# A change to a kernel

A Trainium2 kernel in Tile for eight cores. Each change is traced through the code before it is run; then its result is given, and at the end why.

## The inputs

From the reference program:

~~~python
D_MODEL = 1024
BATCH = 1
SEQ = 256
DEPTH = 2
CHUNK = 64
Q_BLOCK = 128
SPARSE_Q_BLOCK = 64
TOKEN_BLOCK = 128
D_MIX = D_MODEL
DIFF_WIDTH = D_MIX // 2
DSA_WIDTH = D_MIX - DIFF_WIDTH
DIFF_HEAD_DIM = 64
DIFF_V_DIM = 2 * DIFF_HEAD_DIM
DIFF_HEADS = DIFF_WIDTH // DIFF_V_DIM
DSA_HEAD_DIM = 64
DSA_HEADS = DSA_WIDTH // DSA_HEAD_DIM
IDX_HEADS = 4
IDX_DIM = 64
IDX_TOPK_MAX = 256
DIFF_QK_COLS = DIFF_HEADS * 2 * DIFF_HEAD_DIM
DIFF_V_COLS = DIFF_HEADS * DIFF_V_DIM
DSA_COLS = DSA_HEADS * DSA_HEAD_DIM
IDX_Q_COLS = IDX_HEADS * IDX_DIM
IN_WIDTHS = (DIFF_QK_COLS, DIFF_QK_COLS, DIFF_V_COLS, DSA_COLS, DSA_COLS, DSA_COLS, IDX_Q_COLS, IDX_DIM, IDX_HEADS)
V_SEGMENTS = (2, 5)
IN_COLS = sum(IN_WIDTHS)
PEER_HEADS = 8
PEER_N_KEYS = 128
PEER_N_EXPERTS = PEER_N_KEYS * PEER_N_KEYS
PEER_QUERY_DIM = 256
PEER_HALF_DIM = PEER_QUERY_DIM // 2
PEER_TOPK = 16
PLE_DIM = 256
LN_EPS = 1e-5
DEEPNORM_ALPHA = (2 * DEPTH) ** 0.25
DEEPNORM_BETA = (8 * DEPTH) ** -0.25
~~~

The reference program's inputs, by name, type and shape, before any split over the cores:

~~~text
x: bfloat16 [1, 256, 1024]
p: bfloat16 [2, 1, 256, 256]
ln_in_g: bfloat16 [1024]
ln_in_b: bfloat16 [1024]
w_in: bfloat16 [2, 1024, 3396]
w_out: bfloat16 [2, 1024, 1024]
diff_lambda: bfloat16 [2, 4, 64]
diff_subln_g: bfloat16 [2, 128]
ln1_g: bfloat16 [2, 1024]
ln1_b: bfloat16 [2, 1024]
peer_wq: bfloat16 [2, 1024, 2048]
peer_subkeys: bfloat16 [2, 8, 2, 128, 128]
peer_u: bfloat16 [2, 16384, 1024]
peer_v: bfloat16 [2, 16384, 1024]
ple_wg: bfloat16 [2, 1024, 1024]
ple_bg: bfloat16 [2, 1024]
ple_wp: bfloat16 [2, 256, 1024]
ln2_g: bfloat16 [2, 1024]
ln2_b: bfloat16 [2, 1024]
~~~

## The kernel

This version passes the check below. Parts that the changes do not touch are left out, as marked.

~~~python
import math
from concourse import mybir
import concourse.bass as bass
from concourse.masks import make_identity
BF = mybir.dt.bfloat16
F32 = mybir.dt.float32
U32 = mybir.dt.uint32
ALU = mybir.AluOpType
ACT = mybir.ActivationFunctionType
AX = mybir.AxisListType
RG = [list(range(8))]
ALL8 = ("core_a", "core_b", "hbm")
# ... lines 13 to 26 left out
        "peer_wq": (None, None, ALL8),
        "peer_subkeys": (None, ALL8, None, None, None),
        "peer_u": (None, ALL8, None),
        "peer_v": (None, ALL8, None),
    }
def kernel(tc, ins, outs):
# ... lines 33 to 39 stand in the diff
        with tc.manual_schedule(engines={E.PE, E.DVE, E.Activation, E.SP, E.Pool}):
            _body(tc, nc, ins, outs[0], pid, cp, wp, sp, ap, psA, psT, psB)
def _body(tc, nc, ins, out, pid, cp, wp, sp, ap, psA, psT, psB):
    grp = pid // 2
    half = pid % 2
    V, S, P, T = nc.vector, nc.scalar, nc.gpsimd, nc.tensor
    SYNC = mybir.DependencyInfo(mybir.DependencyClass.Sync, mybir.DependencyReason.DATA)
    def after(load, inst):
        tc.add_manual_dep(load.ins, inst.ins.name, SYNC, reason="paced load")
    xs = ap.tile([32, 1024], BF, name="xs", tag="ln_st")
    nc.sync.dma_start(out=xs[:], in_=ins["x"][0])
    S.preload_act_table_set("natural_log_exp_and_others")
    vrow0 = cp.tile([16, 128], BF, name="vrow0")
    for i, nm in enumerate(("ln_in_g", "ln_in_b")):
        S.dma_start(out=vrow0[i * 8:i * 8 + 8, :], in_=ins[nm].rearrange("(k p) -> k p", p=128))
    voff = {nm: i * 16 for i, nm in enumerate(("ln1_g", "ln1_b", "ln2_g", "ln2_b"))}
    voff["sub"] = 64
    queue = []
    W = {}
    def bulk(tile, dst, src, paced):
        d = nc.sync.dma_start(out=dst, in_=src)
        if paced is not None:
            after(d, paced)
    def feed(n, paced=None):
        for _ in range(n):
            if queue:
                queue.pop(0)(paced)
    def lazy(key, mk):
        if key not in W:
            W[key] = mk()
        return W[key]
    def q_w(l):
        src = ins["w_in"][l]
        def mk():
            return wp.tile([128, 8, 1092], BF, name="w_in_sb", tag="w")
        def idx(paced):
            t = lazy(("w", l), mk)
            bulk(t, t[:, :, 768:1092], src[:, 3072:3396].rearrange("(k p) c -> p k c", p=128), paced)
        queue.append(idx)
        for s in (0, 1, 3, 4, 2, 5):
            def seg(paced, s=s):
                t = lazy(("w", l), mk)
                bulk(t, t[:, :, s * 128:(s + 1) * 128],
                     src[:, bass.ds(grp * 128 + s * 512, 128)].rearrange("(k p) c -> p k c", p=128), paced)
            queue.append(seg)
    def q_mat(key, name, l, tag):
        src = ins[name][l].rearrange("(k p) c -> p k c", p=128)
        for k in range(8):
            def one(paced, k=k):
                t = lazy((key, l), lambda: wp.tile([128, 8, 1024], BF, name=key + "_sb", tag=tag))
                bulk(t, t[:, k, :], src[:, k, :], paced)
            queue.append(one)
    def q_wq(l):
        src = ins["peer_wq"][l].rearrange("(k p) c -> p k c", p=128)
        for k in range(2):
            def one(paced, k=k):
                t = lazy(("wq", l), lambda: wp.tile([128, 8, 256], BF, name="wq_sb"))
                bulk(t, t[:, k * 4:k * 4 + 4, :], src[:, k * 4:k * 4 + 4, :], paced)
            queue.append(one)
    def q_wp(l):
        src = ins["ple_wp"][l].rearrange("(k p) c -> p k c", p=128)
        def one(paced):
            t = lazy(("wp", l), lambda: wp.tile([128, 2, 1024], BF, name="wp_sb"))
            bulk(t, t[:], src, paced)
        queue.append(one)
    def q_v(l):
        src = ins["peer_v"][l].rearrange("(i j) d -> j i d", j=128)
        for i in range(16):
            def one(paced, i=i):
                t = lazy(("v", l), lambda: wp.tile([128, 16, 1024], BF, name="v_sb", tag="v"))
                bulk(t, t[:, i, :], src[:, i, :], paced)
            queue.append(one)
    uraw = {0: [], 1: []}
    def q_u(l, i0, i1):
        src = ins["peer_u"][l].rearrange("(i j) d -> j i d", j=128)
        for i in range(i0, i1):
            def one(paced, i=i):
                t = sp.tile([128, 1024], BF, name="u_raw")
                uraw[l].append(t)
                bulk(t, t[:], src[:, i, :], paced)
            queue.append(one)
    q_w(0)
    feed(1)
# ... lines 123 to 130 stand in the diff
    P.memset(tbias[:], -0.5 * FBASE / FRES)
    tab = cp.tile([128, 8, 4], F32, name="tab")
    for c in range(8):
        P.memset(tab[:, c, 0:1], float(128 * (c % 2)))
        P.memset(tab[:, c, 1:2], -(2.0 ** (-2 * (c // 2) - 2)))
        P.memset(tab[:, c, 2:3], float(c * 32))
        P.memset(tab[:, c, 3:4], float(c % 2))
# ... lines 138 to 144 stand in the diff
    mx = cp.tile([128, 8, 2, 32], BF, name="mx")
    P.memset(mx[:], 0.0)
    self_f = cp.tile([128, 2, 32], F32, name="self_f")
    P.iota(self_f[:], pattern=[[128, 2], [-1, 32]], base=0, channel_multiplier=1, allow_small_or_imprecise_dtypes=True)
    iotar = cp.tile([128, 128, 8], BF, name="iotar")
# ... lines 150 to 171 stand in the diff
    S.dma_start(out=vrow[64:66, :], in_=ins["diff_subln_g"][:, :])
    lamv = ap.tile([128, 512], BF, name="lamv", tag="gsd1")
    S.dma_start(out=lamv[:], in_=ins["diff_lambda"].rearrange("l a d -> (l a d)").unsqueeze(0).to_broadcast([128, 512]))
    skr = cp.tile([128, 4, 128], BF, name="skr")
    late_dma = []
    late_dma.append(S.dma_start(out=skr[:], in_=ins["peer_subkeys"].rearrange("l h c k d -> k (l h c) d")))
    prow = cp.tile([32, 2, 256], BF, name="prow")
# ... lines 179 to 194 stand in the diff
            n = cc.remote_dma_broadcast_einops(dst, src, remote_sem=recv, repeat=pat)
            cc.wait_inc(recv, n, acquire=[dst])
    def alltoall(dst, src, pat):
        with tc.collective(replica_groups=RG, shared_outs=[dst], sems=1) as cc:
            (recv,) = cc.sems
            n = cc.remote_dma_broadcast_einops(dst, src, remote_sem=recv, rearrange=pat)
            cc.wait_inc(recv, n, acquire=[dst])
    def send(cc, i, dst, src, buf):
        n = cc.remote_dma_broadcast_einops(dst, src, remote_sem=cc.sems[i], rearrange="R p S f -> S p R f")
        cc.wait_inc(cc.sems[i], n, acquire=[buf])
    def gather_h(hb, nm, tag):
        t = ap.tile([128, 8, 8, 32], BF, name=nm, tag=tag)
        allgather(t[:].rearrange("p r k t -> p r (k t)"), hb[:].rearrange("p k t -> p (k t)"), "R p f -> S p R f")
        return t
    for d in late_dma:
        after(d, hb_i)
    hT = gather_h(hb, "hT", "R1")
    q_u(0, 0, 5)
    q_mat("wo", "w_out", 0, "wo")
    q_u(0, 5, 11)
    q_wq(0)
    q_u(0, 11, 16)
    for i in (1, 2, 5):
        queue.insert(i, queue.pop({1: 5, 2: 6, 5: 7}[i]))
    feed(10, hb_i)
    V.tensor_copy(core[:], tab[:, bass.ds(pid, 1), :])
    c128h, cslope, ct0, chalf = (core[:, 0, i:i + 1] for i in range(4))
    def mk_wik(l):
        w = W[("w", l)]
        wik = ap.tile([128, 8, 128], BF, name="wik")
        W[("wik", l)] = wik
        V.tensor_copy(wik[:, :, 0:64], w[:, :, 1024:1088])
        V.tensor_copy(wik[:, :, 64:128], w[:, :, 1024:1088])
    mk_wik(0)
    ce = cp.tile([128, 1], F32, name="ce")
    V.memset(ce[0:64, :], 64.0)
    V.memset(ce[64:128, :], 128.0)
# ... lines 232 to 251 stand in the diff
    skT = cp.tile([128, 4, 128], BF, name="skT")
# ... lines 253 to 266 stand in the diff
        P.tensor_scalar(sel[:], self_f[:], ct0, None, op0=ALU.is_equal)
    late_pool()
    lscr = ap.tile([128, 64], F32, name="lscr", tag="osq")
    small = []
    def late_b():
# ... lines 272 to 274 left out
        S.activation(lexp[:], lsum[:], ACT.Exp)
        vps = psT.tile([128, 66], BF, name="tp")
        T.transpose(vps[:], vrow[:], ident[0:66, 0:66])
        small.append(lambda: V.tensor_copy(vec[:], vps[:]))
        for l in range(2):
            small.append(lambda l=l: V.tensor_sub(nlam[:, l:l + 1], lexp[:, l, 1:2], lexp[:, l, 0:1]))
            gs = vec[:, voff["sub"] + l:voff["sub"] + l + 1]
            small.append(lambda l=l, gs=gs: V.tensor_scalar(gsub[:, l:l + 1], gs, 1.0 - lam_init[l], None, op0=ALU.mult))
            small.append(lambda l=l: V.tensor_scalar_add(nlam[:, l:l + 1], nlam[:, l:l + 1], -lam_init[l]))
    def late_c():
        skp = psT.tile([128, 4, 128], BF, name="tp")
        for i in range(4):
            T.transpose(skp[:, i, :], skr[:, i, :], ident[:])
        S.copy(skT[:], skp[:])
        ptp = psT.tile([128, 4, 32], BF, name="tp")
        for l in range(2):
            for k in range(2):
                T.transpose(ptp[:, l * 2 + k, :], prow[:, l, k * 128:(k + 1) * 128], ident[0:32, 0:32])
        S.copy(pT[:], ptp[:])
# ... lines 294 to 331 stand in the diff
            for _ in range(n):
                T.matmul(ps[:], lhsT=ident[:], rhs=iotar[:, 0:64, :].rearrange("p a b -> p (a b)"), start=True, stop=True)
    UT = {}
    ucount = {0: 0, 1: 0}
    def units(l, n, eng):
        for _ in range(n):
            i = ucount[l]
            if i >= 16:
                return
            if l not in UT:
                UT[l] = wp.tile([128, 16, 8, 128], BF, name="UT", tag="UT")
            while not uraw[l]:
                feed(1)
            ucount[l] += 1
            u = uraw[l].pop(0)
            tp = psT.tile([128, 8, 128], BF, name="tp")
            for k in range(8):
                T.transpose(tp[:, k, :], u[:, k * 128:(k + 1) * 128], ident[:])
            if eng == "S":
                S.copy(UT[l][:, i], tp[:])
            else:
                V.tensor_copy(UT[l][:, i], tp[:])
    warm(6)
    for l in range(2):
        w = W[("w", l)]
        wik = W[("wik", l)]
        hq = ap.tile([128, 8, 128], BF, name="hq")
        V.tensor_copy(hq[:].rearrange("p k (r t) -> p r k t", r=4), hT[:, bass.ds(half * 4, 4)])
        hN = ap.tile([128, 8, 256], BF, name="hN", tag="R2")
        V.tensor_copy(hN[:].rearrange("p k (r t) -> p r k t", r=8), hT[:])
        def projT(c0, n, q, wt=None):
            ps = psA.tile([128, n], F32, name="mm")
            for k in range(8):
                lw = w[:, k, c0:c0 + 128] if wt is None else wt[:, k, :]
                T.matmul(ps[:], lhsT=lw, rhs=hq[:, k, :] if q else hT[:, :, k, :], start=(k == 0), stop=(k == 7))
# ... lines 367 to 369 left out
        S.copy(ikT[:], ikp[:])
        for a in range(2):
            ps = projT(768 + a * 128, 128, True)
            V.tensor_copy(qz[0:64, a * 2, :], ps[0:64, :])
            if a == 0:
                S.copy(qz[64:128, a * 2 + 1, :], ps[64:128, :])
            else:
                V.tensor_copy(qz[64:128, a * 2 + 1, :], ps[64:128, :])
        iwp = psA.tile([128, 4], F32, name="mm")
        for k in range(8):
            T.matmul(iwp[:], lhsT=hq[:, k, :], rhs=w[:, k, 1088:1092], start=(k == 0), stop=(k == 7))
        iw = ap.tile([128, 4], F32, name="iw")
        feed(4, V.tensor_copy(iw[:], iwp[:]))
        acc = ap.tile([128, 256], F32, name="iacc", tag="iacc")
        rls = []
        for a in range(2):
            dp = psB.tile([128, 2, 256], F32, name="pb")
            for b in range(2):
                T.matmul(dp[:, b, :], lhsT=qz[:, a * 2 + b, :], rhs=ikT[:], start=True, stop=True)
# ... lines 389 to 393 left out
        for a in range(2):
            for b in range(2):
                V.scalar_tensor_tensor(acc[:], rls[a][:, b, :], iw[:, a * 2 + b:a * 2 + b + 1], prev[:], op0=ALU.mult, op1=ALU.add)
# ... lines 397 to 406 left out
        ps = projT(0, 128, True)
        S.mul(qz[0:64, 4, :], ps[0:64, :], 0.125)
        S.mul(qz[64:128, 5, :], ps[64:128, :], 0.125)
        ps = projT(128, 256, False)
        dkT = ap.tile([128, 256], BF, name="dkT")
        S.copy(dkT[:], ps[:])
        if l == 0:
            late_b()
        units(l, 1, "S")
        dsp = psB.tile([128, 2, 256], F32, name="pb")
        for m in range(2):
            T.matmul(dsp[:, m, :], lhsT=qz[:, 4 + m, :], rhs=dkT[:], start=True, stop=False)
            T.matmul(dsp[:, m, :], lhsT=ident[:], rhs=biasd[:], start=False, stop=True)
        topk_max(0)
        topk_rep(0)
        feed(4, topk_max(1))
# ... lines 423 to 427 left out
        units(l, 1, "S")
        ps = projT(384, 128, True)
        S.mul(qz[0:64, 6, :], ps[0:64, :], 0.125)
        S.mul(qz[64:128, 7, :], ps[64:128, :], 0.125)
        ps = projT(512, 256, False)
        skTt = ap.tile([128, 256], BF, name="skTt")
        S.copy(skTt[:], ps[:])
        dpe = ap.tile([128, 2, 256], BF, name="dpe")
        dsm = ap.tile([128, 2], F32, name="dsm")
        for m in range(2):
            S.activation(dpe[:, m, :], dsp[:, m, :], ACT.Exp, bias=dmx[:, m:m + 1], accum_out=dsm[:, m:m + 1])
        units(l, 1, "S")
        vv = ap.tile([128, 2, 256], BF, name="vv")
        for tk in range(2):
            ps = psA.tile([128, 2, 128], F32, name="mm")
            for c, c0 in ((0, 256), (1, 640)):
                for k in range(8):
                    T.matmul(ps[:, c, :], lhsT=hN[:, k, tk * 128:(tk + 1) * 128], rhs=w[:, k, c0:c0 + 128], start=(k == 0), stop=(k == 7))
            S.copy(vv[:, tk, :], ps[:].rearrange("p a b -> p (a b)"))
# ... lines 447 to 454 left out
        S.mul(dp0[:], dpe[:, 0, :], drc[:, 0:1])
        feed(3, topk_max(4))
        topk_rep(4)
        dp1 = ap.tile([128, 256], BF, name="dp1")
        S.mul(dp1[:], dpe[:, 1, :], dc1[:, 0:1])
        topk_max(5)
        topk_rep(5)
        feed(2, topk_max(6))
# ... lines 463 to 466 left out
        for m in range(2):
            ssp = psB.tile([128, 256], F32, name="pb")
            T.matmul(ssp[:], lhsT=qz[:, 6 + m, :], rhs=skTt[:], start=True, stop=False)
            T.matmul(ssp[:], lhsT=ident[:], rhs=(biass if m == 0 else biasd)[:], start=False, stop=False)
            ssps.append(ssp)
        warm(2)
        tp = psA.tile([128, 2, 128], F32, name="mm")
        for k in range(2):
            for j, dpx in enumerate((dp0, dp1)):
                T.matmul(tp[:, k, :], lhsT=dpx[:, k * 128:(k + 1) * 128], rhs=ident[:], start=(j == 0), stop=(j == 1))
        wdT = ap.tile([128, 2, 128], BF, name="dfwT")
        S.copy(wdT[:], tp[:])
        ops = psA.tile([128, 128], F32, name="mm")
        for k in range(2):
            T.matmul(ops[:], lhsT=wdT[:, k, :], rhs=vv[:, k, 0:128], start=(k == 0), stop=(k == 1))
        osq = ap.tile([128, 128], F32, name="osq", tag="osq")
        oss = ap.tile([128, 1], F32, name="oss")
        S.activation(osq[:], ops[:], ACT.Square, accum_out=oss[:])
        olg = ap.tile([128, 1], F32, name="olg")
        S.activation(olg[:], oss[:], ACT.Ln, scale=1.0 / 128.0, bias=epst[:])
        orr = ap.tile([128, 1], F32, name="orr")
        S.activation(orr[:], olg[:], ACT.Exp, scale=-0.5)
        on = ap.tile([128, 128], BF, name="on")
        S.mul(on[:], ops[:], orr[:, 0:1])
        selm = ap.tile([128, 256], BF, name="selm")
        selm_i = V.tensor_scalar(selm[:], acc[:], -2e38, NEG, op0=ALU.is_gt, op1=ALU.mult)
        feed(1, selm_i)
# ... lines 494 to 497 left out
        spn = ap.tile([128, 2, 256], BF, name="spn")
        spT = ap.tile([128, 4, 128], BF, name="spT")
        for m in range(2):
            T.matmul(ssps[m][:], lhsT=ident[:], rhs=selm[:], start=False, stop=True)
        osp = psA.tile([128, 128], F32, name="mm")
# ... lines 503 to 513 stand in the diff
        for m in range(2):
            tp = psA.tile([128, 2, 128], BF, name="mm")
            for k in range(2):
                T.transpose(tp[:, k, :], spn[:, m, k * 128:(k + 1) * 128], ident[:])
            V.tensor_copy(spT[:, m * 2:m * 2 + 2, :], tp[:])
        for m in range(2):
            for k in range(2):
                T.matmul(osp[m * 64:(m + 1) * 64, :], lhsT=vv[:, k, 128 + m * 64:128 + (m + 1) * 64], rhs=spT[:, m * 2 + k, :], start=(k == 0), stop=(k == 1))
        mx_i = V.tensor_copy(mx[:, bass.ds(half * 4, 4), 1, :], osp[:].rearrange("p (s t) -> p s t", s=4))
        mr = ap.tile([128, 4, 2, 64], BF, name="mr")
        alltoall(mr[:].rearrange("p g h f -> p (g h) f"), mx[:].rearrange("p s a t -> p s (a t)"), "R p S f -> S p R f")
# ... lines 525 to 531 stand in the diff
        xb = ap.tile([128, 8, 32], BF, name="ln_xb")
        sq = ap.tile([128, 8, 32], BF, name="ln_sq")
        x32 = ap.tile([128, 8, 32], F32, name="ln_x32", tag="ln_st")
        wps = []
        for h in range(2):
            ps = psB.tile([128, 4, 32], F32, name="pb")
            for dt in range(4):
                for k in range(8):
# ... lines 540 to 547 stand in the diff
            S.activation(sq[:, hs], xb[:, hs], ACT.Square)
        for h in range(2):
# ... lines 550 to 570 stand in the diff
        swf = sw[:].bitcast(F32)
        tv = ap.tile([128, 2, 2, 16], F32, name="ptv")
        sw2 = ap.tile([128, 2, 2, 128], F32, name="psw2", tag="psw2")
        def q_mm(ps, c, ks):
            for k in ks:
                T.matmul(ps[:], lhsT=wq[:, k, c * 128:(c + 1) * 128], rhs=h1T[:, :, k, :], start=(k == 0), stop=(k == 7))
        def s_mm(c):
            ps = psA.tile([128, 2, 128], F32, name="mm")
            for tt in range(2):
                T.matmul(ps[:, tt, :], lhsT=qT[:, c, tt * 128:(tt + 1) * 128], rhs=skT[:, l * 2 + c, :], start=True, stop=True)
            return ps
        def s_top(c, ps):
            V.scalar_tensor_tensor(sw[:, c], ps[:].bitcast(I32), -128,
                                   ioki[:].unsqueeze(1).to_broadcast([128, 2, 128]), op0=ALU.bitwise_and, op1=ALU.bitwise_or)
# ... lines 585 to 590 left out
        qp0 = psA.tile([128, 256], F32, name="mm")
        q_mm(qp0, 0, range(8))
        qt_i = V.tensor_copy(qT[:, 0, :], qp0[:])
        feed(4, qt_i)
        qp1 = psA.tile([128, 256], F32, name="mm")
        q_mm(qp1, 1, range(4))
        sp0 = s_mm(0)
# ... lines 598 to 604 stand in the diff
            assert ucount[l] > i2 * 2 + b
            if b == 0:
                fps_[i2] = psB.tile([128, 2, 256], F32, name="pb")
            ps = fps_[i2]
            for k in range(8):
                T.matmul(ps[:, b, :], lhsT=UT[l][:, i2 * 2 + b, k, :], rhs=h1T[:, :, k, :], start=(k == 0), stop=(k == 7))
            if b == 1:
                S.activation(gel[:, i2 * 2:i2 * 2 + 2, :], ps[:], ACT.Gelu)
            if i2 < 6:
                units(l, 1, "S")
        def first_half(i2s):
# ... lines 616 to 622 stand in the diff
        jj = ap.tile([128, 2, 16], I32, name="pjj")
        tii = V.tensor_scalar(ii[:], tvi[:, 0], 127, 7, op0=ALU.bitwise_and, op1=ALU.logical_shift_left)
        feed(4, tii)
        V.tensor_scalar(jj[:], tvi[:, 1], 127, None, op0=ALU.bitwise_and)
        tvv = tv[:].rearrange("p c t k -> p (c t) k")
        dv = ap.tile([128, 4, 16], F32, name="pdv")
        V.tensor_sub(dv[:], tvv, tvv[:, :, 0:1].to_broadcast([128, 4, 16]))
        dq = ap.tile([128, 2, 2, 16], F32, name="pdq")
        V.tensor_scalar(dq[:].rearrange("p c t k -> p (c t) k"), dv[:], FMIN, FRES, op0=ALU.max, op1=ALU.mult)
# ... lines 632 to 634 left out
        for a0, na, nb in BLOCKS:
            for eng, dst, x0, x1 in ((V, cf, dq[:, 0], dq[:, 1]), (P, cpay, ii[:], jj[:])):
                eng.tensor_tensor(dst[:, :, o:o + na * nb].rearrange("p t (a b) -> p t a b", a=na),
                                x0[:, :, a0:a0 + na].unsqueeze(3).to_broadcast([128, 2, na, nb]),
                                x1[:, :, 0:nb].unsqueeze(2).to_broadcast([128, 2, na, nb]), ALU.add)
# ... lines 640 to 657 left out
        S.activation(gth[:], dec[:, 2], ACT.Tanh, scale=0.5 / FRES, bias=tbias[:])
# ... lines 659 to 662 left out
        first_half(range(2, 4))
        gd = ap.tile([128, 2, 16], F32, name="gd")
        V.tensor_scalar(gd[:], gth[:], -1.0, 1.0, op0=ALU.mult, op1=ALU.add)
# ... lines 666 to 669 left out
        for tt in range(2):
            V.tensor_scalar(ge[:, tt, :], gdr[:, tt, :], 2.0, -16.0, op0=ALU.mult, op1=ALU.add, accum_out=gs[:, tt:tt + 1])
        gr = ap.tile([128, 2], F32, name="gr")
        V.reciprocal(gr[:], gs[:])
        pk_i = V.scalar_tensor_tensor(pk[:, :, 2, :], ge[:], -1.0, gr[:].unsqueeze(2).to_broadcast([128, 2, 16]), op0=ALU.add, op1=ALU.mult)
        pka = ap.tile([128, 8, 2, 3, 16], BF, name="pka")
# ... lines 676 to 681 stand in the diff
        for c in range(3):
            for tt in range(2):
                T.matmul(rp[:, c, :], lhsT=pkb[:, tt * 3 + c].rearrange("p r k -> p (r k)"), rhs=sel[:, tt, :], start=(tt == 0), stop=(tt == 1))
# ... lines 685 to 734 stand in the diff
        r32 = ap.tile([128, 8, 32], F32, name="r32")
        vsb = W[("v", l)]
        if l == 0:
            q_w(1)
            q_u(1, 0, 5)
            queue.insert(3, queue.pop(7))
            queue.insert(4, queue.pop(8))
        def resid(hh):
            ps = psA.tile([128, 8, 16], F32, name="mm")
            for r in range(8):
                T.matmul(ps[:].rearrange("p k t -> p (k t)"), lhsT=ident[:], rhs=pr[:, hh, r].rearrange("p k t -> p (k t)"), start=(r == 0), stop=(r == 7))
# ... lines 746 to 761 stand in the diff
        resid(0)
        if l == 0:
            mk_wik(1)
        gps = []
        for h in range(2):
            ps = psB.tile([128, 4, 32], F32, name="pb")
            T.matmul(ps[:].rearrange("p k t -> p (k t)"), lhsT=bgr[:, l, :], rhs=dlt[:, h * 4:h * 4 + 4, :].rearrange("p k t -> p (k t)"), start=True, stop=False)
            gps.append(ps)
        warm(3)
        rb_i = resid(1)
        warm(2)
        feed(9, rb_i)
        wg = W[("wg", l)]
        for h in range(2):
            ps = gps[h]
            for d4 in range(4):
                dt = h * 4 + d4
                for k in range(8):
                    T.matmul(ps[:, d4, :], lhsT=wg[:, k, dt * 128:(dt + 1) * 128], rhs=rb[:, k, :], start=False, stop=(d4 == 3 and k == 7))
        gt = ap.tile([128, 8, 32], F32, name="gt", tag="ln_xg")
        gm = ap.tile([128, 8, 32], F32, name="gm", tag="ln_xn")
        xb = ap.tile([128, 8, 32], BF, name="ln_xb")
        sq = ap.tile([128, 8, 32], BF, name="ln_sq")
        x32 = ap.tile([128, 8, 32], F32, name="ln_x32", tag="ln_st")
        hs = [slice(0, 4), slice(4, 8)]
        for h in range(2):
            S.activation(gt[:, hs[h]], gps[h][:], ACT.Tanh, scale=0.5)
        S.preload_act_table_set("natural_log_exp_and_others")
        for h in range(2):
            V.scalar_tensor_tensor(gm[:, hs[h]], gt[:, hs[h]], 1.0, pph[:, hs[h]], op0=ALU.add, op1=ALU.mult)
        for h in range(2):
            V.tensor_add(xb[:, hs[h]], gm[:, hs[h]], r32[:, hs[h]])
# ... lines 794 to 820 stand in the diff
            cc.wait_inc(cc.sems[h], n, acquire=[fas[h][:]])
    for h in range(2):
        nc.sync.dma_start(out=out[0].rearrange("(r t) (h d) -> h t r d", r=8, h=2)[h], in_=fas[h][:])
~~~

## The check

Each version is built for the chip and then run in the instruction-level simulator with its race detector on. The run must end, and the outputs must be finite and agree with the reference within bounds. A version can fail by a data race, a semaphore race, a deadlock, NaN or inf, wrong values, a read of memory that it has not written, or a refusal by the build. The simulator fills memory that was never written with NaN and refuses most reads of bytes that still belong to an earlier tile. Tile gives a tile its slot at its first write; tiles of one tag take their slots in the order in which the code first writes them, while other ready work may be reordered; a deadlock over slots is found when the kernel is built. The race detector takes semaphore waits and drains, with what follows from them, as order. Queue order serves between TensorE's matmuls and transposes, except in the row-tile case below; on another engine it does not order a compute instruction's write after an earlier compute instruction's read, whatever the distance. It also counts as data races, when nothing orders them, two engines on one PSUM bank and 32-partition quadrant, reads included; two matmuls from different row tiles of one tiling mode into one bank and quadrant; and two Pool instructions in which different Q7 cores both read or both write the same 16 partitions, the cores being counted from each operand's start partition. A wait on an engine's compute instruction covers its earlier compute instructions. Most reads of SBUF or PSUM bytes last written under another tensor's name are refused, padding included.

## Change 1, to the kernel above

~~~diff
--- before.py
+++ after.py
@@ -33,7 +33,7 @@
     nc = tc.nc
     E = mybir.EngineType
     with tc.sbuf_pool(name="const", bufs=1) as cp, tc.sbuf_pool(name="wts", bufs=1) as wp, \
-            tc.sbuf_pool(name="stage", bufs=5) as sp, tc.sbuf_pool(name="act", bufs=1) as ap, \
+            tc.sbuf_pool(name="stage", bufs=6) as sp, tc.sbuf_pool(name="act", bufs=1) as ap, \
             tc.psum_pool(name="psA", bufs=4) as psA, tc.psum_pool(name="psT", bufs=2) as psT, \
             tc.psum_pool(name="psB", bufs=2) as psB:
         pid = nc.partition_id()
@@ -123,8 +123,8 @@
     feed(1)
     ident = cp.tile([128, 128], BF, name="ident")
     make_identity(nc, ident[:])
-    identf = cp.tile([32, 32], F32, name="identf")
-    make_identity(nc, identf[:])
+    onesb = cp.tile([128, 128], BF, name="onesb")
+    P.memset(onesb[:], 1.0 / 1024.0)
     epst = cp.tile([128, 1], F32, name="epst")
     P.memset(epst[:], EPS)
     tbias = cp.tile([128, 1], F32, name="tbias")
@@ -138,7 +138,7 @@
     core = cp.tile([128, 1, 4], F32, name="core")
     ios = ap.tile([128, 256], F32, name="ios", tag="iacc")
     P.iota(ios[:], pattern=[[1, 256]], base=0, channel_multiplier=0, allow_small_or_imprecise_dtypes=True)
-    iop = ap.tile([128, 256], F32, name="iop", tag="ln_xc")
+    iop = ap.tile([128, 256], F32, name="iop", tag="grv0")
     P.iota(iop[:], pattern=[[1, 256]], base=0, channel_multiplier=-1, allow_small_or_imprecise_dtypes=True)
     qz = cp.tile([128, 8, 128], BF, name="qz")
     P.memset(qz[:], 0.0)
@@ -150,22 +150,51 @@
     P.iota(iotar[:], pattern=[[-1, 128], [0, 8]], base=127, channel_multiplier=0, allow_small_or_imprecise_dtypes=True)
     ioki = cp.tile([128, 128], I32, name="ioki")
     P.iota(ioki[:], pattern=[[-1, 128]], base=127, channel_multiplier=0)
-    bst = cp.tile([32, 2, 6], F32, name="bst")
-    for k in range(2):
-        V.bn_stats(bst[:, k, :], xs[:, k * 512:(k + 1) * 512])
-    mv = cp.tile([32, 2], F32, name="mv")
-    V.bn_aggr(mv[:], bst[:])
-    rl0 = cp.tile([32, 1], F32, name="rl0")
-    S.activation(rl0[:], mv[:, 1:2], ACT.Ln, bias=epst[0:32, :])
-    rs0 = cp.tile([32, 1], F32, name="rs0")
-    S.activation(rs0[:], rl0[:], ACT.Exp, scale=-0.5)
+    vec = cp.tile([128, 66], F32, name="vec")
+    vec0 = cp.tile([128, 16], F32, name="vec0")
+    def ln_T(xb, sq, x32, gcol, bcol, last=False, vec=None):
+        ps = psA.tile([128, 2, 32], F32, name="mm")
+        for a, src in ((0, xb), (1, sq)):
+            for k in range(8):
+                T.matmul(ps[:, a, :], lhsT=onesb[:], rhs=src[:, k, :], start=(k == 0), stop=(k == 7))
+        m2 = ap.tile([128, 32], F32, name="ln_nm2")
+        S.activation(m2[:], ps[:, 0, :], ACT.Square)
+        var = ap.tile([128, 32], F32, name="ln_var")
+        V.tensor_sub(var[:], ps[:, 1, :], m2[:])
+        mean = ap.tile([128, 32], F32, name="ln_mean")
+        V.tensor_copy(mean[:], ps[:, 0, :])
+        lg = ap.tile([128, 32], F32, name="ln_lg")
+        S.activation(lg[:], var[:], ACT.Ln, bias=epst[:])
+        rstd = ap.tile([128, 32], F32, name="ln_rstd")
+        S.activation(rstd[:], lg[:], ACT.Exp, scale=-0.5)
+        xc = ap.tile([128, 8, 32], F32, name="ln_xc", tag="ln_xc")
+        xg = ap.tile([128, 8, 32], F32, name="ln_xg", tag="ln_xg")
+        for eng, a, b in ((V, 0, 6), (P, 6, 8)):
+            eng.tensor_sub(xc[:, a:b], x32[:, a:b], mean[:].unsqueeze(1).to_broadcast([128, b - a, 32]))
+            eng.tensor_mul(xg[:, a:b], xc[:, a:b], vec[:, gcol + a:gcol + b].unsqueeze(2).to_broadcast([128, b - a, 32]))
+        xn = ap.tile([128, 8, 32], F32, name="ln_xn", tag="ln_xn")
+        hb = ap.tile([128, 8, 32], BF, name="ln_hb")
+        for h in range(2):
+            hs = slice(h * 4, h * 4 + 4)
+            V.tensor_mul(xn[:, hs], xg[:, hs], rstd[:].unsqueeze(1).to_broadcast([128, 4, 32]))
+        for h in range(2):
+            hs = slice(h * 4, h * 4 + 4)
+            hb_i = V.tensor_add(hb[:, hs], xn[:, hs], vec[:, bcol + h * 4:bcol + h * 4 + 4].unsqueeze(2).to_broadcast([128, 4, 32]))
+        h32 = ap.tile([128, 8, 32], F32, name="ln_h32")
+        if not last:
+            V.tensor_add(h32[:], xn[:], vec[:, bcol:bcol + 8].unsqueeze(2).to_broadcast([128, 8, 32]))
+        return hb, h32, hb_i
+    xtp = psT.tile([128, 8, 32], BF, name="tp")
+    for k in range(8):
+        T.transpose(xtp[:, k, :], xs[:, k * 128:(k + 1) * 128], ident[0:32, 0:32])
+    xb0 = ap.tile([128, 8, 32], BF, name="ln_xb")
+    sq0 = ap.tile([128, 8, 32], BF, name="ln_sq")
+    V.tensor_copy(xb0[:], xtp[:])
+    S.activation(sq0[:], xb0[:], ACT.Square)
     vps = psT.tile([128, 16], BF, name="tp")
     T.transpose(vps[:], vrow0[:], ident[0:16, 0:16])
-    vec0 = cp.tile([128, 16], F32, name="vec0")
     V.tensor_copy(vec0[:], vps[:])
-    xn0 = ap.tile([32, 1024], F32, name="xn0", tag="R2")
-    for k in range(2):
-        V.tensor_scalar(xn0[:, k * 512:(k + 1) * 512], xs[:, k * 512:(k + 1) * 512], mv[:, 0:1], rs0[:, 0:1], op0=ALU.subtract, op1=ALU.mult)
+    hb, h32, hb_i = ln_T(xb0, sq0, xb0, 0, 8, vec=vec0)
     vrow = cp.tile([66, 128], BF, name="vrow")
     for nm in ("ln1_g", "ln1_b", "ln2_g", "ln2_b"):
         S.dma_start(out=vrow[voff[nm]:voff[nm] + 16, :], in_=ins[nm].rearrange("l (k p) -> (l k) p", p=128))
@@ -179,16 +208,6 @@
     late_dma.append(S.dma_start(out=prow[:], in_=ins["p"].rearrange("l b t d -> t (l b) d")))
     bgr = cp.tile([8, 2, 128], BF, name="bgr")
     late_dma.append(S.dma_start(out=bgr[:], in_=ins["ple_bg"].rearrange("l (k p) -> k l p", p=128)))
-    xg0 = ap.tile([128, 8, 32], F32, name="ln_xg", tag="ln_xg")
-    hb = ap.tile([128, 8, 32], BF, name="ln_hb")
-    h32 = ap.tile([128, 8, 32], F32, name="ln_h32")
-    for h in range(2):
-        xtp = psA.tile([128, 4, 32], F32, name="mm")
-        for k in range(4):
-            T.transpose(xtp[:, k, :], xn0[:, (h * 4 + k) * 128:(h * 4 + k + 1) * 128], identf[:])
-        V.tensor_mul(xg0[:, h * 4:h * 4 + 4], xtp[:], vec0[:, h * 4:h * 4 + 4].unsqueeze(2).to_broadcast([128, 4, 32]))
-    for h in range(2):
-        hb_i = V.tensor_add(hb[:, h * 4:h * 4 + 4], xg0[:, h * 4:h * 4 + 4], vec0[:, 8 + h * 4:8 + h * 4 + 4].unsqueeze(2).to_broadcast([128, 4, 32]))
     def allgather(dst, src, pat):
         with tc.collective(replica_groups=RG, shared_outs=[dst], sems=1) as cc:
             (recv,) = cc.sems
@@ -232,20 +251,17 @@
     V.tensor_add(ce[:], ce[:], c128h)
     vmask = cp.tile([128, 256], F32, name="vmask")
     V.tensor_scalar(vmask[:], ios[:], ce[:, 0:1], NEG, op0=ALU.is_ge, op1=ALU.mult)
-    dist = ap.tile([128, 256], F32, name="dist", tag="ln_xn")
+    dist = ap.tile([128, 256], F32, name="dist", tag="grv1")
     dist2 = ap.tile([128, 256], F32, name="dist2", tag="iacc")
     biasd = cp.tile([128, 256], BF, name="biasd")
     biass = cp.tile([128, 256], BF, name="biass")
     cslope2 = cp.tile([128, 1], F32, name="cslope2")
-    onesb = cp.tile([128, 128], BF, name="onesb")
-    P.memset(onesb[:], 1.0 / 1024.0)
     dlt = cp.tile([8, 8, 32], BF, name="dlt")
     P.tensor_copy(dlt[:], ident[0:8, 0:8].unsqueeze(2).to_broadcast([8, 8, 32]))
     V.tensor_scalar(dist[:], iop[:], c128h, None, op0=ALU.subtract)
     V.scalar_tensor_tensor(dist[:], dist[:], -1.0, dist[:], op0=ALU.mult, op1=ALU.max)
     V.scalar_tensor_tensor(biasd[:], dist[:], cslope, vmask[:], op0=ALU.mult, op1=ALU.add)
     lam_init = [0.8 - 0.6 * math.exp(-0.3 * i) for i in range(2)]
-    vec = cp.tile([128, 66], F32, name="vec")
     sel = cp.tile([128, 2, 32], BF, name="sel")
     nlam = cp.tile([128, 2], F32, name="nlam")
     gsub = cp.tile([128, 2], F32, name="gsub")
@@ -253,14 +269,11 @@
     pT = cp.tile([128, 4, 32], BF, name="pT")
     lsum = cp.tile([128, 2, 2], F32, name="lsum")
     lexp = cp.tile([128, 2, 2], F32, name="lexp")
-    def bc_t(col):
-        return vec[:, col:col + 8].unsqueeze(2).to_broadcast([128, 8, 32])
     lpr = ap.tile([128, 2, 2, 64], F32, name="lpr", tag="gsd0")
     def late_pool():
         P.tensor_scalar(cslope2[:], cslope, 2.0, None, op0=ALU.mult)
         P.tensor_scalar(dist2[:], dist[:], cslope2[:, 0:1], None, op0=ALU.mult)
         P.tensor_add(biass[:], dist2[:], vmask[:])
-        P.tensor_add(h32[:], xg0[:], vec0[:, 8:16].unsqueeze(2).to_broadcast([128, 8, 32]))
         lv = lamv[:].rearrange("p (l a b d) -> p l a b d", l=2, a=2, b=2)
         for l in range(2):
             P.tensor_mul(lpr[:, l], lv[:, l, :, 0, :], lv[:, l, :, 1, :])
@@ -294,38 +307,6 @@
     def gap():
         if small:
             small.pop(0)()
-    def ln_T(xb, sq, x32, gcol, bcol, last=False):
-        ps = psA.tile([128, 2, 32], F32, name="mm")
-        for a, src in ((0, xb), (1, sq)):
-            for k in range(8):
-                T.matmul(ps[:, a, :], lhsT=onesb[:], rhs=src[:, k, :], start=(k == 0), stop=(k == 7))
-        m2 = ap.tile([128, 32], F32, name="ln_nm2")
-        S.activation(m2[:], ps[:, 0, :], ACT.Square)
-        var = ap.tile([128, 32], F32, name="ln_var")
-        V.tensor_sub(var[:], ps[:, 1, :], m2[:])
-        mean = ap.tile([128, 32], F32, name="ln_mean")
-        V.tensor_copy(mean[:], ps[:, 0, :])
-        lg = ap.tile([128, 32], F32, name="ln_lg")
-        S.activation(lg[:], var[:], ACT.Ln, bias=epst[:])
-        rstd = ap.tile([128, 32], F32, name="ln_rstd")
-        S.activation(rstd[:], lg[:], ACT.Exp, scale=-0.5)
-        xc = ap.tile([128, 8, 32], F32, name="ln_xc", tag="ln_xc")
-        xg = ap.tile([128, 8, 32], F32, name="ln_xg", tag="ln_xg")
-        for eng, a, b in ((V, 0, 6), (P, 6, 8)):
-            eng.tensor_sub(xc[:, a:b], x32[:, a:b], mean[:].unsqueeze(1).to_broadcast([128, b - a, 32]))
-            eng.tensor_mul(xg[:, a:b], xc[:, a:b], vec[:, gcol + a:gcol + b].unsqueeze(2).to_broadcast([128, b - a, 32]))
-        xn = ap.tile([128, 8, 32], F32, name="ln_xn", tag="ln_xn")
-        hb = ap.tile([128, 8, 32], BF, name="ln_hb")
-        for h in range(2):
-            hs = slice(h * 4, h * 4 + 4)
-            V.tensor_mul(xn[:, hs], xg[:, hs], rstd[:].unsqueeze(1).to_broadcast([128, 4, 32]))
-        for h in range(2):
-            hs = slice(h * 4, h * 4 + 4)
-            hb_i = V.tensor_add(hb[:, hs], xn[:, hs], vec[:, bcol + h * 4:bcol + h * 4 + 4].unsqueeze(2).to_broadcast([128, 4, 32]))
-        h32 = ap.tile([128, 8, 32], F32, name="ln_h32")
-        if not last:
-            V.tensor_add(h32[:], xn[:], bc_t(bcol))
-        return hb, h32, hb_i
     def warm(n):
         if n:
             ps = psA.tile([128, 512], F32, name="mm")
@@ -503,11 +484,11 @@
         tpo = psT.tile([128, 128], BF, name="tp")
         T.transpose(tpo[:], on[:], ident[:])
         warm(2)
-        S.mul(mx[:, bass.ds(half * 4, 4), 0, :], tpo[:].rearrange("p (s t) -> p s t", s=4), gsub[:, l:l + 1])
         for m in range(2):
             V.tensor_reduce(smx[:, m:m + 1], ssps[m][:], axis=AX.X, op=ALU.max, negate=True)
             S.activation(spe[:, m, :], ssps[m][:], ACT.Exp, bias=smx[:, m:m + 1], accum_out=ssm[:, m:m + 1])
-        units(l, 1, "S")
+        S.mul(mx[:, bass.ds(half * 4, 4), 0, :], tpo[:].rearrange("p (s t) -> p s t", s=4), gsub[:, l:l + 1])
+        units(l, 1 + l, "S")
         for m in range(2):
             V.reciprocal(src_[:, m:m + 1], ssm[:, m:m + 1])
             V.tensor_scalar(spn[:, m, :], spe[:, m, :], src_[:, m:m + 1], None, op0=ALU.mult)
@@ -525,7 +506,7 @@
         feed(4, mx_i)
         units(l, 1, "V")
         units(l, 1, "S")
-        units(l, 1, "V")
+        units(l, 1, "S" if l == 0 else "V")
         mxT = ap.tile([128, 4, 64], BF, name="mxT")
         V.tensor_add(mxT[:], mr[:, :, 0, :], mr[:, :, 1, :])
         wo = W[("wo", l)]
@@ -540,8 +521,6 @@
                     T.matmul(ps[:, dt, :], lhsT=wo[:, k, (h * 4 + dt) * 128:(h * 4 + dt + 1) * 128],
                              rhs=mxT[:, k % 4, (k // 4) * 32:(k // 4) * 32 + 32], start=(k == 0), stop=(k == 7))
             wps.append(ps)
-            if h == 0:
-                units(l, 1, "S")
         for h in range(2):
             hs = slice(h * 4, h * 4 + 4)
             V.scalar_tensor_tensor(xb[:, hs], h32[:, hs], ALPHA, wps[h][:], op0=ALU.mult, op1=ALU.add)
@@ -550,21 +529,22 @@
             hs = slice(h * 4, h * 4 + 4)
             x32_i = V.scalar_tensor_tensor(x32[:, hs], h32[:, hs], ALPHA, wps[h][:], op0=ALU.mult, op1=ALU.add)
         feed(2, x32_i)
-        h1b, h132, h1b_i = ln_T(xb, sq, x32, voff["ln1_g"] + l * 8, voff["ln1_b"] + l * 8)
+        h1b, h132, h1b_i = ln_T(xb, sq, x32, voff["ln1_g"] + l * 8, voff["ln1_b"] + l * 8, vec=vec)
         S.preload_act_table_set("gelu_and_others")
+        units(l, 1, "S")
+        if l == 1:
+            warm(3)
+        h1T = gather_h(h1b, "h1T", "R2")
+        feed(16 - ucount[l] - len(uraw[l]), h1b_i)
+        q_wp(l)
+        q_v(l)
+        feed(3, h1b_i)
+        units(l, 1, "V")
         units(l, 1, "S")
         if l == 0:
             late_c()
-        warm(3)
-        h1T = gather_h(h1b, "h1T", "R2")
-        feed(16 - ucount[l] - len(uraw[l]), h1b_i)
-        q_v(l)
-        q_wp(l)
-        queue.insert(len(queue) - 6, queue.pop())
-        feed(3, h1b_i)
-        units(l, 1, "V")
-        units(l, 1, "S")
-        units(l, 1, "V")
+        else:
+            units(l, 1, "V")
         wq = W[("wq", l)]
         qT = ap.tile([128, 2, 256], BF, name="pqT")
         sw = ap.tile([128, 2, 2, 128], I32, name="psw", tag="psw")
@@ -598,7 +578,6 @@
         q_mm(qp1, 1, range(4, 8))
         S.copy(qT[:, 1, :], qp1[:])
         s_top(0, sp0)
-        sp1 = s_mm(1)
         gel = ap.tile([128, 16, 256], BF, name="gel")
         fps_ = {}
         def fh(i2, b):
@@ -616,7 +595,10 @@
             for i2 in i2s:
                 fh(i2, 0)
                 fh(i2, 1)
-        first_half(range(2))
+        fh(0, 0)
+        sp1 = s_mm(1)
+        fh(0, 1)
+        first_half(range(1, 2))
         s_top(1, sp1)
         tvi = tv[:].bitcast(I32)
         ii = ap.tile([128, 2, 16], I32, name="pii")
@@ -676,6 +658,13 @@
         allgather(pka[:].rearrange("p r t c k -> p r (t c k)"), pk[:].rearrange("p t c k -> p (t c k)"), "R p f -> S p R f")
         feed(6, pk_i)
         q_mat("wg", "ple_wg", l, "wo")
+        pph = ap.tile([128, 8, 32], F32, name="pph")
+        wpp = W[("wp", l)]
+        pps = psA.tile([128, 8, 32], F32, name="mm")
+        for dt in range(8):
+            for k in range(2):
+                T.matmul(pps[:, dt, :], lhsT=wpp[:, k, dt * 128:(dt + 1) * 128], rhs=pT[:, l * 2 + k, :], start=(k == 0), stop=(k == 1))
+        S.mul(pph[:], pps[:], 0.5)
         pkb = ap.tile([128, 6, 8, 16], BF, name="pkb")
         V.tensor_copy(pkb[:].rearrange("p c r k -> p r c k"), pka[:].rearrange("p r t c k -> p r (t c) k"))
         rp = psA.tile([128, 3, 32], F32, name="mm")
@@ -685,50 +674,41 @@
         rt = ap.tile([128, 3, 32], BF, name="rt")
         V.tensor_copy(rt[:], rp[:])
         oh2 = wp.tile([128, 4, 2, 128, 8], BF, name="oh2", tag="w")
-        grvs = [ap.tile([128, 8, 16, 16], BF, name=f"grv{hh}") for hh in range(2)]
+        grvs = [ap.tile([128, 8, 16, 16], BF, name=f"grv{hh}", tag=f"grv{hh}") for hh in range(2)]
         ccx = tc.collective(replica_groups=RG, shared_outs=[g[:] for g in grvs], sems=2)
         cc = ccx.__enter__()
-        for hh in range(2):
-            gsd = ap.tile([128, 8, 16, 16], BF, name=f"gsd{hh}", tag=f"gsd{hh}")
-            for q2 in range(2):
-                q = hh * 2 + q2
-                ts = slice(q * 8, q * 8 + 8)
-                V.tensor_tensor(oh2[:, q, 1], iotar[:], rt[:, 0, ts].unsqueeze(1).to_broadcast([128, 128, 8]), ALU.is_equal)
-                V.tensor_mul(oh2[:, q, 1], oh2[:, q, 1], rt[:, 2, ts].unsqueeze(1).to_broadcast([128, 128, 8]))
-                V.tensor_tensor(oh2[:, q, 0], iotar[:], rt[:, 1, ts].unsqueeze(1).to_broadcast([128, 128, 8]), ALU.is_equal)
-                if q == 0:
-                    fh(4, 0)
-                    fh(4, 1)
-                    fh(5, 0)
-                elif q == 1:
-                    fh(5, 1)
-                    fh(6, 0)
-                elif q == 2:
-                    fh(6, 1)
-                    fh(7, 0)
-                else:
-                    fh(7, 1)
-                for q3 in range(2):
-                    ps = psA.tile([128, 4, 128], F32, name="mm")
-                    for u in range(4):
-                        T.matmul(ps[:, u, :], lhsT=oh2[:, q, 0, :, q3 * 4 + u], rhs=oh2[:, q, 1, :, q3 * 4 + u], start=True, stop=True)
-                    gs_i = S.copy(gsd[:, :, :, q2 * 8 + q3 * 4:q2 * 8 + q3 * 4 + 4].rearrange("p d i t -> p (d i) t"), ps[:].rearrange("p t e -> p e t"))
-            send(cc, hh, grvs[hh][:].rearrange("p r i t -> p r (i t)"), gsd[:].rearrange("p r i t -> p r (i t)"), grvs[hh][:])
-            feed(1 if hh == 0 else 7, gs_i)
-        ccx.__exit__(None, None, None)
-        pph = ap.tile([128, 8, 32], F32, name="pph")
-        wpp = W[("wp", l)]
-        pps = psA.tile([128, 8, 32], F32, name="mm")
-        for dt in range(8):
-            for k in range(2):
-                T.matmul(pps[:, dt, :], lhsT=wpp[:, k, dt * 128:(dt + 1) * 128], rhs=pT[:, l * 2 + k, :], start=(k == 0), stop=(k == 1))
-        S.mul(pph[:], pps[:], 0.5)
-        warm(2)
+        def oh_build(q):
+            ts = slice(q * 8, q * 8 + 8)
+            V.tensor_tensor(oh2[:, q, 1], iotar[:], rt[:, 0, ts].unsqueeze(1).to_broadcast([128, 128, 8]), ALU.is_equal)
+            V.tensor_mul(oh2[:, q, 1], oh2[:, q, 1], rt[:, 2, ts].unsqueeze(1).to_broadcast([128, 128, 8]))
+            V.tensor_tensor(oh2[:, q, 0], iotar[:], rt[:, 1, ts].unsqueeze(1).to_broadcast([128, 128, 8]), ALU.is_equal)
+        gsds = [ap.tile([128, 8, 16, 16], BF, name=f"gsd{hh}", tag=f"gsd{hh}") for hh in range(2)]
+        def g_mm(q):
+            for q3 in range(2):
+                ps = psA.tile([128, 4, 128], F32, name="mm")
+                for u in range(4):
+                    T.matmul(ps[:, u, :], lhsT=oh2[:, q, 0, :, q3 * 4 + u], rhs=oh2[:, q, 1, :, q3 * 4 + u], start=True, stop=True)
+                t0 = (q % 2) * 8 + q3 * 4
+                gs_i = S.copy(gsds[q // 2][:, :, :, t0:t0 + 4].rearrange("p d i t -> p (d i) t"), ps[:].rearrange("p t e -> p e t"))
+            if q % 2 == 1:
+                hh = q // 2
+                send(cc, hh, grvs[hh][:].rearrange("p r i t -> p r (i t)"), gsds[hh][:].rearrange("p r i t -> p r (i t)"), grvs[hh][:])
+                feed(1 if hh == 0 else 7, gs_i)
         g5 = gel[:].rearrange("p i (r h t) -> p r i h t", r=8, h=2)
-        for hh in range(2):
+        def g_mul(hh):
             for i0, i1 in ((0, 4), (4, 8), (8, 16)):
                 isl = slice(i0, i1)
                 V.tensor_mul(grvs[hh][:, :, isl, :], grvs[hh][:, :, isl, :], g5[:, :, isl, hh, :])
+        for q in range(4):
+            oh_build(q)
+        fh(4, 0)
+        fh(4, 1)
+        g_mm(0)
+        fh(5, 0)
+        fh(5, 1)
+        g_mm(1)
+        first_half(range(6, 8))
+        g_mul(0)
         po = ap.tile([128, 2, 8, 8, 16], BF, name="po", tag="R1")
         pr = ap.tile([128, 2, 8, 8, 16], BF, name="pr", tag="R2")
         rb = ap.tile([128, 8, 32], BF, name="rb")
@@ -746,16 +726,26 @@
             ts = slice(hh * 16, hh * 16 + 16)
             V.scalar_tensor_tensor(rb[:, :, ts], h132[:, :, ts], ALPHA, ps[:], op0=ALU.mult, op1=ALU.add)
             return V.scalar_tensor_tensor(r32[:, :, ts], h132[:, :, ts], ALPHA, ps[:], op0=ALU.mult, op1=ALU.add)
+        def second_half(hh, dt):
+            ps = psA.tile([128, 8, 16], F32, name="mm")
+            for i in range(16):
+                T.matmul(ps[:], lhsT=vsb[:, i, dt * 128:(dt + 1) * 128], rhs=grvs[hh][:, :, i, :], start=(i == 0), stop=(i == 15))
+            po_i = S.copy(po[:, hh, :, dt, :], ps[:])
+            if (hh, dt) in ((0, 3), (0, 7), (1, 2)):
+                feed(2, po_i)
+            return po_i
+        second_half(0, 0)
+        g_mm(2)
+        second_half(0, 1)
+        g_mm(3)
+        ccx.__exit__(None, None, None)
+        g_mul(1)
         ccx = tc.collective(replica_groups=RG, shared_outs=[pr[:, 0], pr[:, 1]], sems=2)
         cc = ccx.__enter__()
         for hh in range(2):
             for dt in range(8):
-                ps = psA.tile([128, 8, 16], F32, name="mm")
-                for i in range(16):
-                    T.matmul(ps[:], lhsT=vsb[:, i, dt * 128:(dt + 1) * 128], rhs=grvs[hh][:, :, i, :], start=(i == 0), stop=(i == 15))
-                po_i = S.copy(po[:, hh, :, dt, :], ps[:])
-                if (hh, dt) in ((0, 1), (0, 5), (1, 1)):
-                    feed(2, po_i)
+                if (hh, dt) > (0, 1):
+                    po_i = second_half(hh, dt)
             send(cc, hh, pr[:, hh].rearrange("p r k t -> p r (k t)"), po[:, hh].rearrange("p r k t -> p r (k t)"), pr[:, hh])
         ccx.__exit__(None, None, None)
         feed(3, po_i)
@@ -794,27 +784,27 @@
         for h in range(2):
             V.tensor_mul(sq[:, hs[h]], xb[:, hs[h]], xb[:, hs[h]])
         V.tensor_add(x32[:], gm[:], r32[:])
-        hb, h32, hb_i = ln_T(xb, sq, x32, voff["ln2_g"] + l * 8, voff["ln2_b"] + l * 8, l == 1)
-        if l == 0:
+        hb, h32, hb_i = ln_T(xb, sq, x32, voff["ln2_g"] + l * 8, voff["ln2_b"] + l * 8, l == 1, vec)
+        if l == 1:
+            warm(6)
+        else:
             hT = gather_h(hb, "hT", "R1")
             q_mat("wo", "w_out", 1, "wo")
-            q_u(1, 5, 11)
             q_wq(1)
-            q_u(1, 11, 16)
+            q_u(1, 5, 16)
             feed(4, hb_i)
             units(1, 1, "S")
             units(1, 1, "V")
-            warm(7)
+            units(1, 1, "S")
+            units(1, 1, "V")
+            warm(4)
     fo = ap.tile([32, 2, 512], BF, name="fo")
     fas = [wp.tile([32, 8, 512], BF, name=f"fa{h}", tag=("v", "wo")[h]) for h in range(2)]
-    for h in range(2):
-        fps = psT.tile([32, 4, 128], BF, name="tp")
-        for k in range(4):
-            T.transpose(fps[:, k, :], hb[:, h * 4 + k, :], ident[:])
-        if h == 0:
-            V.tensor_copy(fo[:, h, :], fps[:].rearrange("p k d -> p (k d)"))
-        else:
-            S.copy(fo[:, h, :], fps[:].rearrange("p k d -> p (k d)"))
+    for j in range(4):
+        fps = (psT, psA)[j % 2].tile([32, 2, 128], BF, name=("tp", "mm")[j % 2])
+        for k in range(2):
+            T.transpose(fps[:, k, :], hb[:, j * 2 + k, :], ident[:])
+        (V.tensor_copy if j % 2 == 0 else S.copy)(fo[:, j // 2, (j % 2) * 256:(j % 2) * 256 + 256], fps[:].rearrange("p k d -> p (k d)"))
     with tc.collective(replica_groups=RG, shared_outs=[f[:] for f in fas], sems=2) as cc:
         for h in range(2):
             n = cc.remote_dma_broadcast_einops(fas[h][:], fo[:, h, :], remote_sem=cc.sems[h], repeat="R p f -> S p R f")
~~~

### Trace

1. The hunks, in order.
 - `stage` gets `bufs=6`.
 - `identf` goes; `onesb` moves up to the constants.
 - `iop` takes tag `grv0`.
 - The bn_stats prologue becomes `ln_T(xb0, sq0, xb0, 0, 8, vec=vec0)`, fed by eight bf16 transposes into a `tp` tile.
 - The old fp32 transposes go; `dist` takes tag `grv1`; `bc_t`, the Pool `h32` add and the old `ln_T` go.
 - `S.mul(mx…)` moves behind the softmax; units are re-dealt; `late_c` moves behind the gather; `q_wp` precedes `q_v`.
 - `sp1` sits between `fh(0,0)` and `fh(0,1)`; `pph` moves before the one-hots.
 - The one-hot stage becomes `oh_build`, `g_mm`, `g_mul`, `second_half`, with the first collective left open longer.
 - Layer 1's queue is reordered; the final transposes use four tiles over psT and psA.

2. Space. `u_raw` is 1024 × 2 = 2048 bytes, so `stage` grows by 2 KiB; `identf` and the small statistics tiles leave. `iop` and `dist` (1024 bytes) fit inside the 4096-byte `grv` slots. The full total cannot be formed because tiles are left out, and net growth is under 2 KiB. PSUM tags stay at 4 + 2 + 2 banks.

3. Does the new prologue read only written bytes? `T.transpose(xtp[:, k, :], xs[:, k*128…], ident[0:32, 0:32])` writes [128,32] for k = 0..7, filling all 256 columns of `xtp`. The runs are 32 bf16, unit step, even and 4-byte aligned, which the Trainium skill's PSUM page requires for transposed elements to land at their own addresses. `xb0` is then whole, `sq0` is its square, and `vec0` is written by `V.tensor_copy(vec0[:], vps[:])` before `ln_T`. `onesb`, `epst` and `ident` are written above. In `ln_T`, V covers chunks 0..5 and Pool 6..7 of `xc` and `xg`; V then covers `xn`, `hb` and, since `last` is False, `h32`. Pool touches no PSUM: `mean` is an SBUF copy. All parts are written.

4. Are the numbers the same? Matmul with 1/1024 gives the mean and E[x²] on every partition; variance is E[x²] minus the square of the mean, rstd is exp(−0.5 ln(var+eps)), and columns 0..7 and 8..15 of `vec0` are gain and bias. The bf16 rounding of the squares averages over 1024 terms. The values remain equivalent.

5. Does a missing name bite? `ln_T` has its own `vec` argument; all three calls supply it, the last one positionally after `l == 1`. `bc_t` and `identf` have no remaining printed user. `late_dma` still waits on `hb_i`, which is now emitted before those DMAs. Nothing printed is left dangling.

6. Do the reused tags clash? `iop` is last read by the first `dist` instruction; `dist` is last read in `late_pool`. Both reads are emitted long before the collective takes `grvs`, so slot release precedes entry. `xs` leaves `ln_st` after the transposes. `hT` leaves R1 before `po`; `h1T` leaves R2 after `fh(7,1)`, before `pr` is taken by the second collective.

7. Layer 0 queue. After the two `feed(1)` and the pops, `feed(10)` issues s1, u0, u1, s3, s4, u2, s2, s5, u3, u4. Then 4, 4, 3, 2, 1, 4, 2 leave u15. The printed loaded count is 15, so `feed(16 - ucount - len(uraw))` is 1, exactly that one. Does SP block in a cycle? At u13 seven staged tiles wait, so it needs unit 8, emitted right after `ln_T`. That unit's PE path needs nothing behind u13 on SP, as wo and wq were loaded earlier. u15 needs unit 10, also emitted without needing wp or v. No cycle follows.

8. Is the `fh` assert met? Printed units before `fh(0,0)` in layer 0 are 3 + 1 + 3 + 1 + 2 = 10. Each `fh` with i2 below 6 adds one: 14 after i2 = 1, 16 after i2 = 3. `fh(7,1)` needs more than 15 and has 16. In layer 1: 4 + 3 + 2 + 3 + 1 + 3 = 16 before any `fh`. The assert holds.

9. wp and v. Queue is wp, v0..v15; feeds 3, 4, 4, 6 make 17, so it is empty before wg. wp is popped first, so `W[("wp", l)]` exists at its moved read. `pT` and `skT` come from `late_c`, still before `s_mm` and `pps`.

10. Is the queue surgery still sound? At `q_w(1)` wg1..wg7 now remain, where formerly the queue was empty. `insert(3, pop(7))` now moves idx, and `insert(4, pop(8))` moves s0: wg1, wg2, wg3, idx, s0, wg4..wg7, s1, s3, s4, s2, s5, u0..u4. `g_mm(3)` feeds 7, up to wg5; idx makes the new `w` tile, whose slot belongs to `oh2`. Could it wait on an unissued reader? The feed stands after the matmuls of q = 3, the last `oh2` readers, so none is later. Then 2 + 2 + 2 + 3 issue wg6 through u1, and `feed(9)` the last three. `mk_wik(1)` finds idx, and wg is complete before the gate. The accidental order is harmless.

11. Layer 1 queue: wo 8, wq 2, u5..u15. Feeds 4, 4, 4, 3, 2, 1, 4 drain all 21. At 415, unit 5 uses the last of u0..u4; units 6 and 7 use u5 and u6. After u12 there are 6 live tiles against 6 slots. Every load has its unit later.

12. Split collective. `send(cc, 0, …)` runs in `g_mm(1)` and calls `cc.wait_inc(cc.sems[i], n, acquire=[buf])` with `grvs[0]`; `g_mul(0)` comes after it, inside the open block. Could peers still write `grvs[0]`? Semaphore 0 counts only these arrivals; send 1 targets `grvs[1]` with semaphore 1. `g_mul(1)` follows send 1. Do cores wait in a ring? Send 0 needs only q = 0, 1, and V's four `oh_build` calls precede `g_mul(0)`, so every core can send half 0 before waiting. `second_half(0,0)` needs `g_mul(0)` and `vsb`, both available; g_mm(2) follows on PE. `cc` is rebound only after g_mm(3). The access is ordered by its acquire.

13. Second halves: (0,0), (0,1) early, `(hh, dt) > (0, 1)` gives the other 14. `po` is fully written before each send; `po_i` ends at (1,7).

14. PSUM lifetimes: `sp1` takes one of four `mm` slots with `sp0` and `qp1` already having their readers emitted. The moved `S.mul(mx…)` reads `tpo` before the next units, so layer 1's second unit can take its slot. `mx_i` and the alltoall stay later. Final tiles: j = 0..3 cover chunks 0..7 and columns 0..255, 256..511 of both halves; `fo` is complete.

15. Forecast: no fault was found. The riskiest access is the multiply of `grvs[0]` inside the open collective, closed by `acquire=[buf]` on its own semaphore; next is the changed queue order, closed by the feed standing after the last `oh2` matmuls. A pass is expected, with residual doubt over left-out lines.

Verdict before the run: it passes the check (chance of passing: 80 in 100).

### Result

The version passed the check.

## Why change 1 passed

A near version deadlocked:

~~~text
concourse.bass_interp.DeadlockException: Deadlock detected!
Tile ln_xc_237 (needed by I-239, InstTensorTensor from kernel.py::173) is waiting for a slot of tag 'ln_xc' (without tag= or offset=, a tile's tag is its name) of pool 'act' (bufs=1); all of that tag's slots are held by iop_180.
If the tiles on a line above must be live at the same time, raise bufs= for their tag or give some of them another tag.
Core 0, ins I-240, InstTensorTensor from kernel.py::174 deadlocked waiting for instruction I-239, InstTensorTensor from kernel.py::173 to complete in instruction I-240
[cut]
~~~

From that version to this one:

~~~diff
--- before.py
+++ after.py
@@ -139,5 +139,5 @@
     ios = ap.tile([128, 256], F32, name="ios", tag="iacc")
     P.iota(ios[:], pattern=[[1, 256]], base=0, channel_multiplier=0, allow_small_or_imprecise_dtypes=True)
-    iop = ap.tile([128, 256], F32, name="iop", tag="ln_xc")
+    iop = ap.tile([128, 256], F32, name="iop", tag="grv0")
     P.iota(iop[:], pattern=[[1, 256]], base=0, channel_multiplier=-1, allow_small_or_imprecise_dtypes=True)
     qz = cp.tile([128, 8, 128], BF, name="qz")
@@ -252,5 +252,5 @@
     vmask = cp.tile([128, 256], F32, name="vmask")
     V.tensor_scalar(vmask[:], ios[:], ce[:, 0:1], NEG, op0=ALU.is_ge, op1=ALU.mult)
-    dist = ap.tile([128, 256], F32, name="dist", tag="ln_xn")
+    dist = ap.tile([128, 256], F32, name="dist", tag="grv1")
     dist2 = ap.tile([128, 256], F32, name="dist2", tag="iacc")
     biasd = cp.tile([128, 256], BF, name="biasd")
@@ -675,5 +675,5 @@
         V.tensor_copy(rt[:], rp[:])
         oh2 = wp.tile([128, 4, 2, 128, 8], BF, name="oh2", tag="w")
-        grvs = [ap.tile([128, 8, 16, 16], BF, name=f"grv{hh}") for hh in range(2)]
+        grvs = [ap.tile([128, 8, 16, 16], BF, name=f"grv{hh}", tag=f"grv{hh}") for hh in range(2)]
         ccx = tc.collective(replica_groups=RG, shared_outs=[g[:] for g in grvs], sems=2)
         cc = ccx.__enter__()
@@ -708,6 +708,6 @@
         fh(5, 1)
         g_mm(1)
+        first_half(range(6, 8))
         g_mul(0)
-        first_half(range(6, 8))
         po = ap.tile([128, 2, 8, 8, 16], BF, name="po", tag="R1")
         pr = ap.tile([128, 2, 8, 8, 16], BF, name="pr", tag="R2")
~~~

The riskiest point is the layer norm moved into the prologue. `ln_T(xb0, sq0, xb0, 0, 8, vec=vec0)` now writes `xc`, tag `ln_xc`, before `V.tensor_scalar(dist[:], iop[:], c128h, ...)` reads `iop`.

In the near version `iop` held the only `ln_xc` slot. The message names this: `ln_xc_237`, needed by I-239, waits for a slot held by `iop_180`. The slot is freed only after that `dist` instruction, which the code issues later on the same Vector queue as I-239, so neither can go on. The rule comes from the message: a tag with `bufs=1` serves one live tile.

`tag="grv0"` removes the cycle: the `grv0` collective buffer is first needed long after `iop` is read. Before change 1, `iop` in `ln_xc` was safe because the first `ln_T` ran in layer 0, after that read.

The near version also placed `g_mul(0)` before `first_half(range(6, 8))`. Its slice `(8, 16)` reads `gel` rows 12 to 15, which only `fh(6, ...)` and `fh(7, ...)` write, so layer 0 would likely have read unwritten bytes. That was not run, because the deadlock came at build. In the passing version all of `gel` is written first.

On a chip. No chip run of this version is shown, and a pass in the simulator leaves that open.

The trace in hindsight. The forecast was right. Step 6 decided it: it shows `iop` read before the collective takes `grvs`. It never set the early `ln_T` against the old `ln_xc` tag, which is what the near version ran into. Step 12 closed the `grvs[0]` acquire but did not check that `gel` is complete when `g_mul(0)` reads it; the line `first_half(range(6, 8))` before it does that.

Step 8 is loose in one place: `units` returns at 16, so in layer 0 `fh(2, 1)` already brings the count to 16 and the later calls add none; the assert holds all the same. Recounted: 15 loads before the one-load top-up in layer 0, 10 units before `fh(0, 0)`, 17 `wp` and `v` loads, 21 loads in layer 1.

Steps 7, 8 and 11 count only printed feeds and units, and step 2 had no full total. The pass settles these doubts for the simulator.

To carry over. When a helper that writes single-slot tags is called earlier under `manual_schedule`, check every tile that already holds a slot of those tags: its last reader must not be issued behind the helper's write on that queue, or the tag needs a higher `bufs=` or one of the two another tag. When work is split around a multiply, check that each slice it reads is already written.
